# A change to a kernel

A Trainium2 kernel in raw Bass. Each change is traced through the code before it is run; then its result is given, and at the end why.

## The inputs

From the reference program:

~~~python
D_MODEL = 1024
BATCH = 1
SEQ = 512
DEPTH = 1
CHUNK = 64
LEFT_CHUNKS = 8
HEAD_DIM = 64
N_HEADS_A = 8
N_HEADS_B = 8
WIDTH_A = N_HEADS_A * HEAD_DIM
WIDTH_B = N_HEADS_B * HEAD_DIM
MAX_REL = 128
N_REL = 2 * MAX_REL + 1
QUERY_BLOCK = 128
D_FF = 2816
CONV_WIDTH = 3
IN_WIDTH = 3 * WIDTH_A + 3 * WIDTH_B + 2 * D_MODEL
EPS = 1e-6
PLE_DIM = 256
HG_HEADS = 4
HG_DK = 128
HG_DV = 128
HG_KW = HG_HEADS * HG_DK
HG_VW = HG_HEADS * HG_DV
HG_CHUNK = 64
FOX_HEADS = 8
FOX_DH = 64
FOX_W = FOX_HEADS * FOX_DH
FOX_BLOCK = 128
D_FF_2 = ((-(-8 * D_MODEL // 3) + 255) // 256) * 256
OFF_HG_Q = 0
OFF_HG_F = OFF_HG_Q + HG_KW
OFF_HG_I = OFF_HG_F + HG_KW
OFF_HG_G = OFF_HG_I + HG_VW
OFF_FOX_Q = OFF_HG_G + HG_VW
OFF_FOX_K = OFF_FOX_Q + FOX_W
OFF_FOX_V = OFF_FOX_K + FOX_W
OFF_FOX_F = OFF_FOX_V + FOX_W
OFF_GATE = OFF_FOX_F + FOX_HEADS
IN_COLS = OFF_GATE + 2 * D_MODEL
_drawn_inputs = setup_inputs
def setup_inputs(seed=0):
    out = dict(first_inputs(seed))
    for name, value in second_inputs(seed + 1).items():
        if name != "x":
            out[name + "_2"] = value
    return out
def setup_inputs(seed=0):
    import zlib
    import numpy as np
    out = dict(_drawn_inputs(seed))
    spreads = {}
    factors = {'norm1_g': 5.031,
     'q_norm_g': 8.0,
     'k_norm_g': 8.0,
     'rel_bias': 4.553,
     'norm2_g': 3.615,
     'ffn_conv_b': 7.32,
     'norm_mix_g_2': 6.45,
     'hg_lb_logits_2': 8.0,
     'hg_onorm_g_2': 8.0,
     'fox_q_norm_g_2': 21.637,
     'fox_k_norm_g_2': 8.0,
     'norm_ffn_g_2': 18.077,
     'norm_ple_g_2': 64.0,
     'p_2': 2.67,
     'w_ple_gate_2': 3.974,
     'w_ple_proj_2': 2.673}
    for name, (base, spread) in spreads.items():
        noise = np.random.default_rng([zlib.crc32(name.encode()), seed]).standard_normal(out[name].shape)
        drawn = base * np.exp(spread * noise) if base else spread * noise
        out[name] = __import__('jax').numpy.asarray(drawn.astype(out[name].dtype))
    for name, factor in factors.items():
        out[name] = (out[name] * factor).astype(out[name].dtype)
    return out
~~~

## The kernel

This version passes the check below. Parts that the changes do not touch are left out, as marked.

~~~python
import concourse.bass as bass
from concourse import mybir
from contextlib import ExitStack
F32 = mybir.dt.float32
F32R = mybir.dt.float32r
U32 = mybir.dt.uint32
ALU = mybir.AluOpType
ACT = mybir.ActivationFunctionType
AX = mybir.AxisListType
P = 128
S = 512
TB = S // P
D = 1024
DC = D // P
FF = 2816
FC = FF // P
NH = 8
HD = 64
HH = 4
CH = 64
NREL = 257
EPS = 1e-6
NEG = -1e30
SPLIT_SLOTS = 8
RAW_SLOTS = 4
LEVELS = (32, 16, 8, 4, 2, 1)
STEPS = TB * NH
ADDED = 6
LAG = 3
class Phase:
    def __init__(self, name, kc, groups):
        self.name, self.kc, self.groups = name, kc, groups
PHASES = [Phase(*a) for a in (
# ... lines 34 to 39 left out
PH = {}
# ... lines 41 to 46 left out
SLOTS = _slot
OWNER = {name: "adad" for name in ("qB", "kB", "vB", "qA", "kA", "vA", "hi", "fq", "fk", "fv")}
# ... lines 49 to 53 left out
def taken_before(name, g, who):
    total = 0
    for p in PHASES:
        per = OWNER[p.name].count(who)
        if p.name == name:
            return g * per + total if per else total
        total += per * p.groups
    raise KeyError(name)
def previous_group(name, g):
    if g:
        return name, g - 1
    i = PHASES.index(PH[name])
    return (PHASES[i - 1].name, PHASES[i - 1].groups - 1) if i else None
def first_bank(name, g):
    return 4 if (name, g) in (("down1", 0), ("down2", 0), ("pproj", 1)) else 0
def by_tile(name, g):
    return 4 if name in ("out1", "out2", "down1", "down2", "pgate") and g == 1 else 1
def make_schedule():
    s = []
    def run(names, plan=(), fill=True):
        behind = {}
        for at, step in plan:
            behind.setdefault(at, []).append(step)
        n = 0
        for name in names:
            name, _, only = name.partition(":")
            p = PH[name]
            for g in range(p.groups) if not only else [int(only)]:
                for k in range(p.kc):
                    s.append(("slot", name, g, k))
                    if fill and k < p.kc - by_tile(name, g):
                        s.append(("fill", name, g, k))
                    if k == p.kc - 1 and (by_tile(name, g) == 1 or name == "pgate"):
                        s.append(("take", name, g, 0, 4))
                        if fill:
                            s.append(("fill", name, g, k))
                    s.extend(behind.pop(n, ()))
                    n += 1
        assert not behind, behind
    def attention(kind, first, last):
        room = [min(i, STEPS - 1) // NH + 3 for i in range(STEPS + LAG + 3)]
        return [(first + sum(room[:i]) * (last - first + 1) // sum(room), ("att", kind, i))
                for i in range(len(room))]
    def head_norms(q, k, first, first_k):
        tiles = [(at + n, x, n) for x, at in ((q, first), (k, first_k)) for n in range(4)]
        return sorted([(at + 2, ("scale", x, n)) for at, x, n in tiles]
                      + [(at, ("square", x, n)) for at, x, n in tiles], key=lambda x: x[0])
    def residual(name, norm, plan=(), meanwhile=None):
        run([name + ":0"])
        run([name + ":1"], [(1 + j // 2, (what, norm, j)) for j in range(4) for what in ("x_square", "x_add")]
            + list(plan))
        s.extend([("take", name, 1, 0, 1), ("x_square", norm, 4),
                  ("take", name, 1, 1, 2), ("x_square", norm, 5), ("x_add", norm, 4),
                  ("take", name, 1, 2, 3), ("x_square", norm, 6), ("x_add", norm, 5),
                  ("take", name, 1, 3, 4), ("sumsq", norm, 0), ("x_square", norm, 7),
                  ("sumsq", norm, 6), ("sumsq", norm, 7)] + [("warm", norm)] * (meanwhile is None))
        fills = [("fill", name, 1, k) for k in range(PH[name].kc - by_tile(name, 1), PH[name].kc)]
        s.append(("norm", norm, 0))
        if meanwhile:
            run([meanwhile], fill=False)
            name, _, g = meanwhile.partition(":")
            fills += [("fill", name, int(g), k) for k in range(PH[name].kc)]
        s.extend([*fills[:2], ("norm", norm, 1), *fills[2:]])
    s.append(("start",))
    s.extend([("sumsq", 0, 0), ("vec", 0), ("warm", 0), ("norm", 0, 0), ("prefill", 4), ("prefill", 5),
              ("norm", 0, 1), ("prefill", 6), ("prefill", 7)])
    run(["qB", "kB", "vB"], [(16, ("vec", 1))])
    run(["qA", "kA", "vA", "gateB", "branchB", "gateA"],
        attention("B", 0, 23) + head_norms("qA", "kA", 24, 28) + attention("A", 34, 62))
    run(["branchA"])
    residual("out1", 1)
    s.append(("up", "up1"))
    residual("down1", 2, [(4, ("foxw",))])
    levels = []
    for x in range(7):
        levels.append((2 + 3 * x, ("hg_mm", x)))
        if x < 5:
            levels.append((2 + 3 * x, ("hg_prep", x + 1)))
        levels.append((2 + 3 * x, ("hg_merge", x)))
        if x < 5:
            levels.append((2 + 3 * x, ("hg_qk", x + 1)))
    run(["hf", "hq"], [(7, ("hg_decay",)), (15, ("hg_prep", 0)), (15, ("hg_qk", 0))])
    run(["hi", "hg", "fq", "fk", "fv", "gateH", "branchH", "gateF"],
        [(0, ("foxf", 0)), (1, ("foxf", 1)), (5, ("foxf", 2))] + levels
        + [(19 + i, ("hg_scale", i)) for i in range(4)] + [(24, ("hg_kt",))]
        + [(25 + c, ("hg_state", c)) for c in range(7)]
        + [(32 + 2 * p, ("hg_out", p)) for p in range(TB + 1)]
        + head_norms("fq", "fk", 25, 34) + [(42, ("foxc",))]
        + attention("F", 46, 79))
    run(["branchF"])
    residual("out2", 3)
    s.append(("up", "up2"))
    residual("down2", 4, [(4, ("pT",))], "pproj:0")
    run(["pproj:1", "pgate"], [(5 + j, ("xback", j)) for j in range(8)])
    return s
SCHEDULE = make_schedule()
def bank_uses():
    use, count = {}, [0] * 8
    def take(key, bank):
        use[key] = (bank, count[bank])
        count[bank] += 1
    for x in SCHEDULE:
        if x[0] == "start":
            for j in range(4, 8):
                take(("x", j), j)
        elif x[0] in ("vec", "warm"):
            take(x, 5)
        elif x[0] == "sumsq" and x[2] == 0:
            take(("norm", x[1]), 4)
        elif x[0] == "scale":
            take(x, 6)
        elif x[0] == "foxf" and x[1] != 1:
            take(x, 5)
        elif x[0] == "att":
            kind, i = x[1:]
            if i < STEPS:
                take(("sc", kind, i), 4 + i % 2)
            if 0 <= i - LAG < STEPS:
                take(("pt", kind, i - LAG), 6)
            j = i - LAG - 1
            if 0 <= j < STEPS and j % NH == 0:
                take(("out", kind, j // NH), 7)
            j = i - LAG - 2
            if j > 0 and j % NH == 0:
                take(("ot", kind, j // NH - 1), 4 + (i + 1) % 2)
# ... lines 179 to 203 left out
USE = bank_uses()
def square_indices():
    index, n = {}, 0
    for x in SCHEDULE:
        if x[0] == "x_square" and x[2] > 0:
            n += 1
            index[("x_add" if x[2] < ADDED else "sumsq", *x[1:])] = n
        elif x[0] == "square":
            n += 1
            index[("scale", *x[1:])] = n
    return index
SQUARE = square_indices()
CONSUMER = {n: step for step, n in SQUARE.items()}
SUMMED = [step for step in SQUARE if step[0] != "x_add"]
def two_block_kernel(nc, a, out):
    ctx = ExitStack()
    with ctx:
        KB = 1024
# ... lines 222 to 224 left out
        def place(name, shape, dt=F32, offset=None):
            n = 4
            for d in shape[1:]:
                n *= d
            if offset is None:
                offset = at[0]
                at[0] += n + (-n % 64)
            return nc.alloc_sbuf_tensor_at(name, shape, dt, offset=offset)
# ... lines 233 to 245 left out
        vec = place("vec", [P, 53 + 176])
        qk_gain = place("qk_gain", [P, 2])
        lb = place("lb", [P, 6, HH])
# ... lines 249 to 261 left out
        U = at[0]
        assert U + 112 * KB <= nc.sbuf_usable_end, (U, nc.sbuf_usable_end)
        def u(name, kb, shape, dt=F32):
            return place(name, shape, dt, offset=U + kb * KB)
# ... lines 266 to 270 left out
        vrows = u("vrows", 16, [P, 3, P])
# ... lines 272 to 281 left out
        after = [u(f"after{i}", 84 + 2 * i, [P, S]) for i in range(2)]
# ... lines 283 to 296 left out
        state = u("state", 0, [P, NH, S])
# ... lines 298 to 301 left out
        ptok = u("ptok", 100, [P, TB, 256])
        pT_hi = u("pT_hi", 88, [P, 2, S], F32R)
        pT_lo = u("pT_lo", 92, [P, 2, S], F32R)
        pproj = u("pproj", 0, [P, 8, S])
        xback = u("xback", 48, [P, 8, S])
        otok = u("otok", 32, [P, 8, S])
        ps = [ctx.enter_context(nc.psum_tensor(f"bank{i}", [P, S], F32)) for i in range(8)]
        bias_dram = nc.dram_tensor("bias_ext", (NH, 640), F32, kind="Internal").ap()
        c_dram = nc.dram_tensor("c_neg", (NH, S), F32, kind="Internal").ap()
        def sem(name):
            return ctx.enter_context(nc.semaphore(name))
        raw_full = [sem(f"raw_full{i}") for i in range(RAW_SLOTS)]
        hi_full, lo_full = sem("hi_full"), sem("lo_full")
        slot_used = sem("slot_used")
        tile_done = sem("tile_done")
        taken = {"a": sem("taken_act"), "d": sem("taken_dve")}
        act_seq, dve_seq, pool_seq = sem("act_seq"), sem("dve_seq"), sem("pool_seq")
        bank_free = {b: sem(f"bank_free{b}") for b in range(4, 8)}
        const_ready = sem("const_ready")
        const_dve = sem("const_dve")
        x_full = [sem(f"x_full{tb}") for tb in range(TB)]
        gain_full = sem("gain_full")
        vec_full, rb_full, bias_full, small_full = (sem(n) for n in (
            "vec_full", "rb_full", "bias_full", "small_full"))
        vec_done, x_odd, rb_ready, scratch_full = (sem(n) for n in (
            "vec_done", "x_odd", "rb_ready", "scratch_full"))
        xt_done = sem("xt_done")
        x_ready = sem("x_ready")
        sq_ready, sq_used = sem("sq_ready"), sem("sq_used")
        added = sem("added")
        diag_ready, x_sums = sem("diag_ready"), sem("x_sums")
        x_mean, rstd_ready = sem("x_mean"), sem("rstd_ready")
        hf_ready, hhi_ready = sem("hf_ready"), sem("hhi_ready")
        hlo_ready = [sem("hlo_even"), sem("hlo_odd")]
        qkrs_ready = sem("qkrs_ready")
        qk_ready = {n: sem(f"{n}_ready") for n in ("qA", "kA", "fq", "fk")}
        A = {}
        for kind in "BAF":
            A[kind] = {n: sem(f"{n}{kind}") for n in (
                "sc_done", "s_ready", "p_ready", "tr_done", "pv_done", "ot_ready", "ot_done",
                "yhi", "ylo", "keep_ready", "beta_ready", "after_ready")}
        mix_ready, mixhi_ready, mixlo_ready = sem("mix_ready"), sem("mixhi_ready"), sem("mixlo_ready")
        up_sem = {n: {k: sem(f"{n}_{k}") for k in (
            "first", "conv1", "conv2", "silu", "prod", "hi", "lo")} for n in ("up1", "up2")}
        hgs = {n: sem(f"hg_{n}") for n in (
            "lb", "lb_exp", "fg", "k", "log", "b", "diff", "exp", "Q", "K", "lev_done", "merged", "zero",
            "eb", "el", "kt_done", "kt", "u_done", "state", "o_done", "o_sq", "o_ms", "o_rs",
            "o_tok", "ot_done", "y", "yhi", "ylo", "scale", "kd")}
        ff = {n: sem(f"fox_{n}") for n in (
            "w_hi", "w_lo", "mm", "x", "l", "c", "ct", "saved", "rows")}
        p_full, p_done, p_hi, p_lo = (sem(n) for n in ("p_full", "p_done", "p_hi", "p_lo"))
        xback_done, xback_ready = sem("xback_done"), sem("xback_ready")
        out_ready, out_full = sem("out_ready"), sem("out_full")
        def gate(name, j):
            return sig[name][j // 4][:, j % 4, :]
        def of_level(lev, t):
            if lev == 6:
                return t
            m = LEVELS[lev]
            return t.rearrange("p (n w) -> p n w", w=2 * m)[:, :, m:]
        def in_query_order(name, n, bank):
            if name != "qA":
                return qk1[name][:, n, :], bank
            return (qk1[name][:, n, :].rearrange("p (b t) -> p b t", t=P)[:, :, ::-1],
                    bank.rearrange("p (b t) -> p b t", t=P))
        def x_out(e, odd, copy):
            for j in (4 + odd, odd, 2 + odd, 6 + odd):
                e.wait_ge(xt_done, j + 1)
                copy(xT[:, j, :], ps[j][:, :])
                if j >= 4:
                    e.nop().then_inc(bank_free[j], 1)
        def h_rest(e, norm, j):
            e.wait_ge(hhi_ready, norm * DC + j + 1)
            e.tensor_tensor(h_lo[:, j, :], work[j % 2][:, :], h_hi[:, j, :].bitcast(F32), ALU.subtract).then_inc(hlo_ready[j % 2], 1)
        def h_done(e, norm, j):
            e.wait_ge(hlo_ready[j % 2], (norm * DC + j) // 2 + 1)
        def kinds(kind):
            return {"B": ("qB", "kB", "vB", yB), "A": ("qA", "kA", "vA", yA), "F": ("fq", "fk", "fv", yF)}[kind]
        def slots_used(e, name, g, k):
            p = PH[name]
            if k == p.kc - 1:
                e.wait_ge(tile_done, (g + (p.group0 + 1)) * 4)
            else:
                before = p.slot0 - p.group0
                e.wait_ge(slot_used, g * (p.kc - 1) + (before + k + 1))
        def tile_ready(e, name, g, n):
            e.wait_ge(tile_done, g * 4 + (PH[name].group0 * 4 + n + 1))
        def tile_taken(e, name, g, n):
            who = OWNER[name][n]
            e.wait_ge(taken[who], taken_before(name, g, who) + (OWNER[name][:n + 1].count(who)))
        def bank_wait(e, key):
            b, n = USE[key]
            if n:
                e.wait_ge(bank_free[b], n)
            return ps[b]
        def source(name, k, cols):
            r = slice(k * P, (k + 1) * P)
            win = {"qA": 0, "kA": 512, "vA": 1024, "qB": 1536, "kB": 2048, "vB": 2560,
                   "gateA": 3072, "gateB": 4096}
            win2 = {"hq": 0, "hf": 512, "hi": 1024, "hg": 1536, "fq": 2048, "fk": 2560, "fv": 3072,
                    "gateH": 3592, "gateF": 4616}
            rest = {"branchA": "w_branch_a", "branchB": "w_branch_b", "out1": "w_out",
                    "down1": "w_ffn_down", "branchH": "w_branch_a_2", "branchF": "w_branch_b_2",
                    "out2": "w_out_2", "down2": "w_ffn_down_2", "pgate": "w_ple_gate_2",
                    "pproj": "w_ple_proj_2"}
            if name == "up1":
                w = a["w_ffn_up"][0].rearrange("k (t c) -> k t c", t=2)
                return [(slice(0, 512), w[r, :, bass.ds(cols * 256, 256)])]
            if name == "up2":
                return [(slice(0, 256), a["w_ffn_gate_2"][0][r, bass.ds(cols * 256, 256)]),
                        (slice(256, 512), a["w_ffn_up_2"][0][r, bass.ds(cols * 256, 256)])]
            if name in win:
                w, c0 = a["w_in"][0], win[name]
            elif name in win2:
                w, c0 = a["w_in_2"][0], win2[name]
            else:
                w, c0 = a[rest[name]][0], 0
            return [(slice(0, 512), w[r, c0 + cols * 512:c0 + (cols + 1) * 512])]
        block = ctx.enter_context(nc.Block())
        @block.sync
        def _(e):
            for tb in range(TB):
                e.dma_start(xtok[:, tb, :], a["x"][0, tb * P:(tb + 1) * P, :]).then_inc(x_full[tb], 16)
            e.dma_start(vrows[0:8, 0, :], a["norm1_g"].rearrange("a (r c) -> (a r) c", c=P)).then_inc(gain_full, 16)
            def small_loads():
                gains = ("norm1_g", "norm2_g", "norm_mix_g_2", "norm_ffn_g_2", "norm_ple_g_2")
                for i, n in enumerate(gains):
                    if i:
                        yield e.dma_start(vrows[8 * i:8 * i + 8, 0, :], a[n].rearrange("a (r c) -> (a r) c", c=P)).then_inc(vec_full, 16)
                for i, n in enumerate(("q_norm_g", "k_norm_g", "fox_q_norm_g_2", "fox_k_norm_g_2")):
                    yield e.dma_start(vrows[40 + i:41 + i, 0, :].rearrange("a (t c) -> a t c", t=2),
                                a[n][:, None, :].to_broadcast([1, 2, HD])).then_inc(vec_full, 16)
                yield e.dma_start(vrows[44:45, 0, :], a["hg_onorm_g_2"]).then_inc(vec_full, 16)
                yield e.dma_start(vrows[45:53, 0, :], a["hg_lb_logits_2"].rearrange("a (r c) -> (a r) c", c=P)).then_inc(vec_full, 16)
                cw = a["ffn_conv_w"][0].rearrange("t (r c) -> t r c", c=P)
                for t in range(3):
                    row = 44 * (t % 2)
                    yield e.dma_start(vrows[row:row + 44, 1 + t // 2, :], cw[t]).then_inc(vec_full, 16)
                yield e.dma_start(vrows[44:88, 2, :], a["ffn_conv_b"][0].rearrange("(r c) -> r c", c=P)).then_inc(vec_full, 16)
                yield e.dma_start(rb[:, :], a["rel_bias"][0]).then_inc(rb_full, 16)
                yield e.dma_start(fbias[:, :], a["fox_f_bias_2"].rearrange("a h -> h a")).then_inc(small_full, 16)
                with nc.allow_non_contiguous_dma(reason="eight columns of the fused input projection"):
                    yield e.dma_start(wf_raw[:, :, :], a["w_in_2"][0][:, 3584:3592].rearrange("(k p) c -> p k c", p=P)).then_inc(small_full, 16)
            small = small_loads()
            def load(name, g, k, s):
                pos = (PH[name].slot0 + (g * PH[name].kc if isinstance(g, int) else 0) + k)
                if not (isinstance(g, int) and pos < RAW_SLOTS):
                    e.wait_ge(hi_full, s - (RAW_SLOTS - 1))
                    e.wait_ge(lo_full, s - (RAW_SLOTS - 1))
                pos %= RAW_SLOTS
                parts = source(name, k, g)
                for cols, src in parts:
                    dst = w_raw[:, pos, cols]
                    if name == "up1":
                        dst = dst.rearrange("p (t c) -> p t c", t=2)
                    e.dma_start(dst, src).then_inc(raw_full[pos], 32 // len(parts))
            for i, p in enumerate(PHASES):
                if p.name in ("up1", "up2"):
                    with e.Fori(0, p.groups) as g:
                        for k in range(p.kc):
                            load(p.name, g, k, g * p.kc + (p.slot0 + k))
                else:
                    for g in range(p.groups):
                        for k in range(p.kc):
                            load(p.name, g, k, p.slot0 + g * p.kc + k)
# ... lines 467 to 483 left out
        def _(e):
            seq = [0]
            def link(ins):
                seq[0] += 1
                ins.then_inc(pool_seq, 1)
                e.wait_ge(pool_seq, seq[0])
            def lo(pos, s):
                e.wait_ge(hi_full, s + 1)
                e.tensor_tensor(w_lo[:, pos % SPLIT_SLOTS, :], w_raw[:, pos % RAW_SLOTS, :],
                                w_hi[:, pos % SPLIT_SLOTS, :].bitcast(F32), ALU.subtract).then_inc(lo_full, 1)
# ... lines 494 to 515 left out
            for x in SCHEDULE:
# ... lines 517 to 534 left out
                elif x[0] == "att" and x[1] == "B" and 0 <= x[2] - 1 < STEPS:
                    i, n = x[2] - 1, ((x[2] - 1) // NH + 1) * P
                    e.wait_ge(A["B"]["beta_ready"], i + 1)
                    e.wait_ge(A["B"]["after_ready"], i + 1)
                    w = work[i % 4]
                    e.tensor_tensor(w[:, 0:n], w[:, 0:n], after[i % 2][:, 0:n], ALU.mult).then_inc(A["B"]["p_ready"], 1)
                elif x[0] == "hg_decay":
                    e.wait_ge(x_ready, 3 * DC)
                    e.memset(hK[:, :, :], 0.0).then_inc(hgs["zero"], 1)
                elif x[0] == "hg_qk":
                    m = LEVELS[x[1]]
                    k_, e_, o_ = (t[:, :, :].rearrange("p h (n w) -> p (h n) w", w=2 * m)[:, :, 0:m] for t in (hk, hE, hK))
                    e.wait_ge(hgs["zero"], 1)
                    e.wait_ge(hgs["exp"], x[1] + 1)
                    if x[1]:
                        e.wait_ge(hgs["lev_done"], HH * x[1])
                    e.tensor_tensor(o_, k_, e_, ALU.mult).then_inc(hgs["K"], 1)
        def tokens_of(y, kind, qb):
            first = qb * P
            if kind == "A":
                return y[:, :, first + P - 1:(first - 1 if first else None):-1]
            return y[:, :, first:first + P]
        def att_act(e, kind, i):
            a_, ring = A[kind], work[i % 4]
            n = (i // NH + 1) * P
            if i < STEPS and kind == "B":
                e.wait_ge(a_["s_ready"], i + 1)
                if i >= 2:
                    e.wait_ge(a_["after_ready"], i - 1)
                e.activation(keep[i % 2][:, 0:n], ring[:, 0:n], ACT.Sigmoid, scale=-1.0).then_inc(a_["keep_ready"], 1)
                e.activation(ring[:, 0:n], ring[:, 0:n], ACT.Sigmoid).then_inc(a_["beta_ready"], 1)
            elif i < STEPS:
                k = 0 if kind == "A" else 1
                e.wait_ge(a_["s_ready"], i + 1)
                e.activation(ring[:, 0:n], ring[:, 0:n], ACT.Exp, scale=-1.0 if kind == "A" else 1.0,
                             bias=mneg[:, k, i:i + 1], accum_out=rsum[:, k, i:i + 1]).then_inc(a_["p_ready"], 1)
            j = i - LAG - 2
            if j > 0 and j % NH == 0:
                qb = j // NH - 1
                e.wait_ge(a_["ot_done"], qb + 1)
                b, use = USE[("ot", kind, qb)]
                y = kinds(kind)[3]
                e.activation(tokens_of(y[0], kind, qb), ps[b][:, :].rearrange("p (c t) -> p c t", c=4),
                             ACT.Copy).then_inc(a_["yhi"], 1)
        def pt_out(e, kind, j, copy):
            a_ = A[kind]
            n = (j // NH + 1) * P
            e.wait_ge(a_["tr_done"], j + 1)
            if j >= 2:
                e.wait_ge(a_["pv_done"], j - 1)
            b, use = USE[("pt", kind, j)]
            copy(work[4 + j % 2][:, 0:n], ps[b][:, 0:n]).then_inc(bank_free[b], 1)
        def conv_col(tap, tile, half):
            return bass.ds(tile + (53 + 44 * tap + FC * half), 1) if not isinstance(tile, int) else \
                slice(53 + 44 * tap + FC * half + tile, 54 + 44 * tap + FC * half + tile)
        def up_act(e, name, hi):
            p, q = PH[name], up_sem[name]
            def group(g, u_):
# ... lines 593 to 597 left out
                if name == "up1":
                    for n in range(4):
# ... lines 600 to 602 left out
                        e.activation(acc[:, n, :], ps[banks + n][:, :], ACT.Identity,
                                     bias=vec[:, conv_col(3, g * 2 + n % 2, n // 2)],
                                     scale=vec[:, conv_col(2, g * 2 + n % 2, n // 2)]).then_inc(q["first"], 1)
                    for n in range(2):
                        e.wait_ge(taken["d"], taken_before(name, g, "d") + n + 1)
# ... lines 608 to 620 left out
        def up_groups(e, p, group):
            group(0, 0)
            group(1, 1)
            with e.Fori(1, p.groups // 2) as it:
                group(it * 2, 0)
                group(it * 2 + 1, 1)
            group(p.groups - 1, 0)
        @block.scalar
        def _(e):
            seq = [0]
            def link(ins):
                seq[0] += 1
                ins.then_inc(act_seq, 1)
                e.wait_ge(act_seq, seq[0])
            def hi(pos, s, name=None, g=None, k=None):
                r = pos % RAW_SLOTS
                e.wait_ge(raw_full[r], (s - pos) * (32 // RAW_SLOTS) + 32 * (pos // RAW_SLOTS + 1))
                if name:
                    slots_used(e, name, g, k)
                e.activation(w_hi[:, pos % SPLIT_SLOTS, :], w_raw[:, r, :], ACT.Copy).then_inc(hi_full, 1)
            table = [None]
            def uses(name):
                if table[0] != name:
                    e.preload_act_table_set(name + "_and_others")
                table[0] = name
            sq_n = [0]
            def squares_used(n):
                step = CONSUMER[n]
                if step[0] == "x_add":
                    e.wait_ge(added, step[2] + ADDED * (step[1] - 1) + 1)
                else:
                    e.wait_ge(sq_used, SUMMED.index(step) + 1)
            def square(src):
                n = sq_n[0]
                sq_n[0] += 1
                if n >= 2:
                    squares_used(n - 1)
                e.activation(sq_ring[n % 2][:, :], src, ACT.Square).then_inc(sq_ready, 1)
            for x in SCHEDULE:
# ... lines 660 to 683 left out
                elif what == "norm":
                    if x[2] == 0:
# ... lines 686 to 691 left out
                        e.nop().then_inc(bank_free[4], 1)
                        e.activation(work[2][:, :], work[3][:, :], ACT.Exp, scale=-0.5).then_inc(rstd_ready, 1)
                    for j in range(4 * x[2], 4 * x[2] + 4):
                        e.wait_ge(hf_ready, x[1] * DC + j + 1)
                        e.activation(h_hi[:, j, :], work[j % 2][:, :], ACT.Copy).then_inc(hhi_ready, 1)
                elif what == "take":
# ... lines 698 to 702 left out
                    for n in range(first, end):
# ... lines 704 to 707 left out
                        if name in ("qB", "kB", "qA", "kA", "fq", "fk"):
                            o, i_ = in_query_order(name, n, bank)
                            e.activation(o, i_, ACT.Copy, scale=HD ** -0.5 if name == "qB" else 1.0).then_inc(taken["a"], 1)
                        elif name in vtok:
                            e.activation(vtok[name][:, n, :], bank, ACT.Copy).then_inc(taken["a"], 1)
# ... lines 713 to 724 left out
                    if name in ("branchA", "branchF"):
                        for n in range(4):
                            j = 4 * g + n
                            e.wait_ge(mix_ready, (DC if name == "branchF" else 0) + j + 1)
                            e.activation(h_hi[:, j, :], gate("gateA" if name == "branchA" else "gateF", j), ACT.Copy).then_inc(mixhi_ready, 1)
                elif what == "square":
                    tile_taken(e, x[1], 0, x[2])
                    square(qk1[x[1]][:, x[2], :])
                elif what == "scale":
# ... lines 734 to 743 left out
                    e.nop().then_inc(bank_free[b], 1)
                    e.activation(t[:, :], t[:, :], ACT.Exp, scale=-0.5).then_inc(qkrs_ready, 1)
                elif what == "att":
                    uses("sigmoid" if x[1] == "B" else "natural_log_exp")
# ... lines 748 to 829 left out
                    e.tensor_scalar(o, i_, HD ** -0.5 if name == "qB" else 1.0, None,
                                    ALU.mult).then_inc(taken["d"], 1)
# ... lines 832 to 860 left out
                    e.tensor_tensor(h_lo[:, j, :], gate("gateA" if name == "branchA" else "gateF", j),
                                    h_hi[:, j, :].bitcast(F32), ALU.subtract).then_inc(mixlo_ready, 1)
        def att_dve(e, kind, i, link):
# ... lines 864 to 880 left out
            if i < STEPS:
# ... lines 882 to 885 left out
                if kind == "B":
# ... lines 887 to 889 left out
                    e.nop().then_inc(bank_free[b], 1)
                    e.nop().then_inc(a_["s_ready"], 1)
                elif kind == "A":
                    if i == 0:
# ... lines 894 to 898 left out
                    e.nop().then_inc(bank_free[b], 1)
                    e.nop().then_inc(a_["s_ready"], 1)
                else:
                    if i == 0:
# ... lines 903 to 906 left out
                    link(e.tensor_tensor(ring[:, n - P:n], ring[:, n - P:n], causal[:, :], ALU.add))
                    e.tensor_reduce(mneg[:, 1, i:i + 1], ring[:, 0:n], axis=AX.X, op=ALU.max, negate=True).then_inc(a_["s_ready"], 1)
            j = i - LAG - 1
            if 0 <= j < STEPS and j % NH == NH - 1:
                q = j // NH
                e.wait_ge(a_["pv_done"], j + 1)
                if q:
                    e.wait_ge(a_["ot_done"], q)
                b, use = USE[("out", kind, q)]
                o3 = work[6][:, :].rearrange("p (h d) -> p h d", h=NH)
# ... lines 917 to 924 left out
                e.nop().then_inc(bank_free[b], 1)
                e.nop().then_inc(a_["ot_ready"], 1)
            j = i - LAG - 2
            if j > 0 and j % NH == 0:
                q = j // NH - 1
                e.wait_ge(a_["yhi"], q + 1)
                b, use = USE[("ot", kind, q)]
                y = kinds(kind)[3]
                link(e.tensor_tensor(tokens_of(y[1], kind, q), ps[b][:, :].rearrange("p (c t) -> p c t", c=4),
                                     tokens_of(y[0], kind, q).bitcast(F32), ALU.subtract))
                e.nop().then_inc(bank_free[b], 1)
                e.nop().then_inc(a_["ylo"], 1)
        def up_dve(e, name):
            p, q = PH[name], up_sem[name]
# ... lines 939 to 969 left out
        def hg_dve(e, x, link):
            blocks = lambda t, w: t[:, :, :].rearrange("p h (n w) -> p (h n) w", w=w)
            if x[0] == "hg_decay":
                e.wait_ge(hgs["lb_exp"], 1)
                link(e.tensor_tensor(lb[:, 3, :], lb[:, 1, :], lb[:, 2, :], ALU.add))
                link(e.reciprocal(lb[:, 3, :], lb[:, 3, :]))
# ... lines 976 to 981 left out
                link(e.tensor_scalar(hk[:, :, :], hE[:, :, :], -1.0, 1.0, ALU.mult, ALU.add))
                e.nop().then_inc(hgs["fg"], 1)
                e.wait_ge(hgs["log"], 1)
                for h in range(HH):
                    ins = e.tensor_tensor_scan(hb[:, h, :], chunk_start[:, :], hE[:, h, :], 0.0, ALU.mult, ALU.add)
                link(ins)
                link(e.memset(hS[:, :, :], 0.0))
            elif x[0] == "hg_prep":
# ... lines 990 to 996 left out
                link(e.tensor_tensor(e_[:, :, m:], b_[:, :, m:], mid, ALU.subtract))
                e.nop().then_inc(hgs["diff"], 1)
            elif x[0] == "hg_qk":
                lev, m = x[1], LEVELS[x[1]]
                q_, e_, Q_ = (blocks(t, 2 * m) for t in (hq, hE, hQ))
                e.wait_ge(hgs["exp"], lev + 1)
                if lev:
                    e.wait_ge(hgs["lev_done"], HH * lev)
                else:
                    e.wait_ge(hgs["zero"], 1)
                    tile_taken(e, "hq", 0, 3)
                e.tensor_tensor(Q_[:, :, m:], q_[:, :, m:], e_[:, :, m:], ALU.mult).then_inc(hgs["Q"], 1)
            elif x[0] == "hg_merge":
                lev = x[1]
                for h in range(HH):
                    b, use = USE[("lev", lev, h)]
                    e.wait_ge(hgs["lev_done"], HH * lev + h + 1)
                    e.wait_ge(const_ready, 2)
                    mask = of_level(lev, level_mask[:, lev, :].bitcast(U32))[:, None]
# ... lines 1016 to 1018 left out
            elif x[0] == "hg_scale":
                last = lambda t: blocks(t, CH)[:, :, CH - 1:CH]
                if x[1] == 0:
                    e.wait_ge(hgs["lev_done"], HH * 6)
                    e.tensor_tensor(blocks(hK, CH), last(hb).to_broadcast([P, HH * S // CH, CH]), blocks(hb, CH), ALU.subtract).then_inc(hgs["kd"], 1)
                elif x[1] == 1:
                    e.wait_ge(hgs["eb"], 1)
                    e.tensor_tensor(hQ[:, :, :], hq[:, :, :], hE[:, :, :], ALU.mult).then_inc(hgs["scale"], 1)
                elif x[1] == 2:
                    e.tensor_copy(decay[:, :, :].rearrange("p h c -> p (h c)")[:, :, None], last(hE)).then_inc(hgs["scale"], 1)
                else:
                    e.wait_ge(hgs["el"], 1)
                    e.tensor_tensor(hK[:, :, :], hK[:, :, :], hk[:, :, :], ALU.mult).then_inc(hgs["scale"], 1)
            elif x[0] == "hg_state":
                c = x[1]
                b, use = USE[("st", c)]
                e.wait_ge(hgs["u_done"], c + 1)
                if c == 0:
                    link(e.tensor_copy(state[:, 1, :], ps[b][:, :]))
# ... lines 1038 to 1043 left out
                e.nop().then_inc(bank_free[b], 1)
                e.nop().then_inc(hgs["state"], 1)
            elif x[0] == "hg_out":
                if x[1] < TB:
                    pr = x[1]
                    b, use = USE[("ho", pr)]
                    e.wait_ge(hgs["o_sq"], pr + 1)
                    e.tensor_reduce(hstat[:, pr, 0, :], work[0][:, :].rearrange("p (h v) -> p h v", h=HH), axis=AX.X, op=ALU.add).then_inc(hgs["o_ms"], 1)
                    e.wait_ge(hgs["o_rs"], pr + 1)
                    if pr:
                        e.wait_ge(hgs["ot_done"], pr)
                    link(e.tensor_tensor(work[1][:, :].rearrange("p (h v) -> p h v", h=HH), ps[b][:, :].rearrange("p (h v) -> p h v", h=HH),
                                         hstat[:, pr, 2, :][:, :, None].to_broadcast([P, HH, P]), ALU.mult))
                    e.nop().then_inc(bank_free[b], 1)
                    e.nop().then_inc(hgs["o_tok"], 1)
                if x[1] > 0:
                    pr = x[1] - 1
                    b, use = USE[("hot", pr)]
                    e.wait_ge(hgs["ot_done"], pr + 1)
                    tile_taken(e, "hg", 0, 3)
                    c = slice(pr * P, (pr + 1) * P)
# ... lines 1065 to 1068 left out
                    e.nop().then_inc(hgs["y"], 1)
                    e.wait_ge(hgs["yhi"], pr + 1)
                    e.tensor_tensor(yH[1][:, :, c], w3, yH[0][:, :, c].bitcast(F32), ALU.subtract).then_inc(hgs["ylo"], 1)
        @block.vector
        def _(e):
            seq = [0]
            def link(ins):
                seq[0] += 1
                ins.then_inc(dve_seq, 1)
                e.wait_ge(dve_seq, seq[0])
            for x in SCHEDULE:
# ... lines 1080 to 1096 left out
                elif what == "vec":
# ... lines 1098 to 1112 left out
                    e.tensor_tensor(lb[:, 1, :], vec[:, 45:49], lb[:, 0, :], ALU.subtract)
                    e.tensor_tensor(lb[:, 2, :], vec[:, 49:53], lb[:, 0, :], ALU.subtract).then_inc(hgs["lb"], 1)
                elif what == "norm":
                    if x[2] == 0:
                        e.wait_ge(rstd_ready, x[1] + 1)
                    gain = 8 * x[1]
                    def scaled(j):
                        if j >= 2:
                            h_done(e, x[1], j - 2)
                        e.scalar_tensor_tensor(out=work[j % 2][:, :], in0=xT[:, j, :], scalar=vec[:, gain + j:gain + j + 1],
                                               in1=work[2][:, :], op0=ALU.mult, op1=ALU.mult).then_inc(hf_ready, 1)
# ... lines 1124 to 1176 left out
                    e.nop().then_inc(p_lo, 1)
                elif what == "xback":
                    j = x[1]
                    b, use = USE[x]
                    e.wait_ge(xback_done, j + 1)
                    link(e.tensor_copy(xback[:, j, :], ps[b][:, :]))
                    e.nop().then_inc(bank_free[b], 1)
                    e.nop().then_inc(xback_ready, 1)
        def att_pe(e, kind, i):
            a_ = A[kind]
            qn, kn, vn, _ = kinds(kind)
            j = i - LAG - 1
            if 0 <= j < STEPS:
                qb, h = divmod(j, NH)
                if h == 0:
                    bank_wait(e, ("out", kind, qb))
                if j == 0:
                    tile_taken(e, vn, 0, 2)
                    tile_taken(e, vn, 0, 3)
                b, use = USE[("pt", kind, j)]
                e.wait_ge(bank_free[b], use + 1)
                for c in range(qb + 1):
                    mm = e.matmul(ps[7][:, h * HD:(h + 1) * HD], work[4 + j % 2][:, c * P:(c + 1) * P],
                                  vtok[vn][:, c, h * HD:(h + 1) * HD], start=c == 0, stop=c == qb)
                mm.then_inc(a_["pv_done"], 1)
            j = i - LAG
            if 0 <= j < STEPS:
                bank = bank_wait(e, ("pt", kind, j))
                e.wait_ge(a_["p_ready"], j + 1)
                for c in range(j // NH + 1):
                    mm = e.transpose(bank[:, c * P:(c + 1) * P], work[j % 4][:, c * P:(c + 1) * P], ident[:, :])
                mm.then_inc(a_["tr_done"], 1)
            if i < STEPS:
                qb, h = divmod(i, NH)
                if i == 0:
                    if kind == "B":
                        for nm in (qn, kn, vn):
                            tile_taken(e, nm, 0, 2)
                            tile_taken(e, nm, 0, 3)
                    else:
                        e.wait_ge(qk_ready[qn], 4)
                        e.wait_ge(qk_ready[kn], 4)
                r = slice(64 * (h % 2), 64 * (h % 2) + 64)
                n = (qb + 1) * P
                bank = bank_wait(e, ("sc", kind, i))
                e.matmul(bank[:, 0:n], qk1[qn][r, h // 2, qb * P:n], qk1[kn][r, h // 2, 0:n], start=True, stop=True).then_inc(a_["sc_done"], 1)
            j = i - LAG - 2
            if j > 0 and j % NH == 0:
                q = j // NH - 1
                bank = bank_wait(e, ("ot", kind, q))
                e.wait_ge(a_["ot_ready"], q + 1)
                for c in range(4):
                    mm = e.transpose(bank[:, c * P:(c + 1) * P], work[6][:, c * P:(c + 1) * P], ident[:, :])
                mm.then_inc(a_["ot_done"], 1)
        @block.tensor
        def _(e):
            def operand(name, k):
                if name.startswith("branch"):
                    y = {"B": yB, "A": yA, "H": yH, "F": yF}[name[-1]]
                    return y[0][:, k, :], y[1][:, k, :]
                if name.startswith("down"):
                    return g_hi[:, k, :], g_lo[:, k, :]
                if name == "pproj":
                    return pT_hi[:, k, :], pT_lo[:, k, :]
                return h_hi[:, k, :], h_lo[:, k, :]
            norm_of = {"qB": 0, "kB": 0, "vB": 0, "qA": 0, "kA": 0, "vA": 0, "gateB": 0, "gateA": 0,
                       "up1": 1, "hq": 2, "hf": 2, "hi": 2, "hg": 2, "fq": 2, "fk": 2, "fv": 2,
                       "gateH": 2, "gateF": 2, "up2": 3, "pgate": 4}
            def activations_ready(name, g, k):
                first = isinstance(g, int) and g == 0
                if not first:
                    return
                if name in norm_of and name in ("qB", "up1", "hf", "up2", "pgate"):
# ... lines 1250 to 1254 left out
                elif name.startswith("branch") and k == 0:
                    if name == "branchH":
                        e.wait_ge(hgs["ylo"], TB)
                    else:
                        e.wait_ge(A[name[-1]]["ylo"], TB)
                elif name == "pproj" and k == 0:
                    e.wait_ge(p_lo, 1)
            def tile_products(name, g, k, banks, n):
                p = PH[name]
                pos = (p.slot0 + (g * p.kc if isinstance(g, int) else 0) + k) % SPLIT_SLOTS
                x_hi, x_lo = operand(name, k)
                c = slice(n * P, (n + 1) * P)
                if name in ("vB", "vA", "fv", "hi", "pproj", "pgate"):
                    ops = [(x_hi[:, c], w_lo[:, pos, :]), (x_lo[:, c], w_hi[:, pos, :]), (x_hi[:, c], w_hi[:, pos, :])]
                else:
                    ops = [(w_lo[:, pos, c], x_hi), (w_hi[:, pos, c], x_lo), (w_hi[:, pos, c], x_hi)]
                for i, (l, r) in enumerate(ops):
                    mm = e.matmul(ps[banks + n][:, :], l, r, start=k == 0 and i == 0, stop=k == p.kc - 1 and i == 2)
                return mm
# ... lines 1274 to 1291 left out
            for x in SCHEDULE:
# ... lines 1293 to 1307 left out
                elif what == "vec":
                    bank = bank_wait(e, x)
                    e.wait_ge(*((gain_full, 16), (vec_full, 16 * 14))[x[1]])
                    for i, n, c in (((0, 8, 0),), ((0, 53, 0), (1, 88, 53), (2, 88, 141)))[x[1]]:
                        mm = e.transpose(bank[:, c:c + n], vrows[0:n, i, :], ident[0:n, 0:n])
# ... lines 1313 to 1344 left out
                    def group(g, u_):
                        def check(n):
                            if isinstance(g, int) and g == 0:
                                tile_taken(e, *previous_group(name, 0), n)
                            elif isinstance(g, int) and g == 1:
                                b, use = USE[(name, 4 + n)]
                                e.wait_ge(bank_free[b], use)
                            else:
                                tile_taken(e, name, g - 2, n)
                        for k in range(p.kc):
                            slot(name, g, k, 4 * u_, check)
# ... lines 1356 to 1375 left out
                elif what == "hg_mm":
# ... lines 1377 to 1381 left out
                    for h in range(HH):
                        bank = bank_wait(e, ("lev", lev, h))
                        for pr in range(TB):
                            c = slice(pr * P, (pr + 1) * P)
                            mm = e.matmul(of_level(lev, bank[:, c]), k_[:, h, c], of_level(lev, q_[:, h, c]), start=True, stop=True)
                        mm.then_inc(hgs["lev_done"], 1)
                elif what == "hg_kt":
                    e.wait_ge(hgs["scale"], 3)
                    for h in range(HH):
                        bank = bank_wait(e, ("kt", h))
                        for pr in range(TB):
                            c = slice(pr * P, (pr + 1) * P)
                            mm = e.transpose(bank[:, c], hK[:, h, c], ident[:, :])
                        mm.then_inc(hgs["kt_done"], 1)
                elif what == "hg_state":
                    c = x[1]
# ... lines 1398 to 1405 left out
                    for h in range(HH):
                        mm = e.matmul(bank[:, h * P:(h + 1) * P], hKt[r, h, pr * P:(pr + 1) * P], hv[r, pr, h * P:(h + 1) * P],
                                      start=True, stop=True)
                    mm.then_inc(hgs["u_done"], 1)
                elif what == "hg_out":
                    if x[1] < TB:
                        pr = x[1]
                        bank = bank_wait(e, ("ho", pr))
                        e.wait_ge(hgs["state"], min(2 * pr + 1, 7))
                        for h in range(HH):
                            v = slice(h * P, (h + 1) * P)
                            e.matmul(bank[:, v], hS[:, h, pr * P:(pr + 1) * P], hv[:, pr, v], start=True, stop=False, skip_group_check=True)
                            for half in range(2):
                                c = 2 * pr + half
                                if c:
                                    mm = e.matmul(bank[64 * half:64 * half + 64, v], hQ[:, h, c * CH:(c + 1) * CH], state[:, c, v],
                                                  start=False, stop=True, skip_group_check=True)
                        mm.then_inc(hgs["o_done"], 1)
                    if x[1] > 0:
                        pr = x[1] - 1
                        bank = bank_wait(e, ("hot", pr))
                        e.wait_ge(hgs["o_tok"], pr + 1)
                        for h in range(HH):
                            mm = e.transpose(bank[:, h * P:(h + 1) * P], work[1][:, h * P:(h + 1) * P], ident[:, :])
                        mm.then_inc(hgs["ot_done"], 1)
                elif what == "pT":
                    e.wait_ge(p_full, 16)
# ... lines 1433 to 1443 left out
_INS = ['x', 'norm1_g', 'w_in', 'q_norm_g', 'k_norm_g', 'rel_bias', 'w_branch_a', 'w_branch_b', 'w_out',
# ... lines 1445 to 1448 left out
def kernel(**inputs):
# ... lines 1450 to 1454 left out
    for name in _INS:
        v = np.ascontiguousarray(inputs[name])
        arrays[f"in_{name}"] = v
        aps[name] = nc.dram_tensor(f"in_{name}", v.shape, mybir.dt.from_np(v.dtype), kind="ExternalInput").ap()
    out = nc.dram_tensor("out_x", (1, S, D), F32, kind="ExternalOutput").ap()
# ... lines 1460 to 1463 left out
~~~

## The check

Each version is built for the chip and then run in the instruction-level simulator with its race detector on. The run must end, and the outputs must be finite and agree with the reference within bounds. A version can fail by a data race, a semaphore race, a deadlock, NaN or inf, wrong values, a read of memory that it has not written, or a refusal by the build. The simulator fills memory that was never written with NaN and refuses most reads of bytes that still belong to an earlier tile.

## Change 1, to the kernel above

~~~diff
--- before.py
+++ after.py
@@ -117,9 +117,8 @@
     s.append(("start",))
     s.extend([("sumsq", 0, 0), ("vec", 0), ("warm", 0), ("norm", 0, 0), ("prefill", 4), ("prefill", 5),
               ("norm", 0, 1), ("prefill", 6), ("prefill", 7)])
-    run(["qB", "kB", "vB"], [(16, ("vec", 1))])
-    run(["qA", "kA", "vA", "gateB", "branchB", "gateA"],
-        attention("B", 0, 23) + head_norms("qA", "kA", 24, 28) + attention("A", 34, 62))
+    run(["qB", "kB", "vB", "qA", "kA", "vA", "gateB", "branchB", "gateA"],
+        [(16, ("vec", 1))] + attention("B", 22, 47) + head_norms("qA", "kA", 48, 52) + attention("A", 58, 86))
     run(["branchA"])
     residual("out1", 1)
     s.append(("up", "up1"))
~~~

### Trace

1. The diff, in order.
   - The two `run` calls over `qB, kB, vB` and `qA, ..., gateA` become one, so the slot counter `n` no longer restarts at `qA`.
   - `("vec", 1)` keeps index 16.
   - `attention("B", 0, 23)` becomes `attention("B", 22, 47)`.
   - Head norms go from 24, 28 to 48, 52, and attention A from 34..62 to 58..86.
   - Touched are step order in `SCHEDULE`, banks 4 to 7 through `bank_uses`, and waits on `taken`, `tile_done` and `bank_free`. No buffer, shape or operand changes.

2. Slot positions. `D = 1024` gives 8 K-tiles for a projection, and each of `qB`, `kB`, `vB` fills 512 columns, one group. Thus `qB` takes n = 0..7, `kB` 8..15, `vB` 16..23, and `qA` starts at 24. The `PHASES` rows are left out, but the old plan agrees: old B attention over 0..23 spanned `qA, kA, vA`, and head norms began at 24. Old index 0 corresponds to new 24, old 24 to 48, old 34 to 58 and old 62 to 86. Every item moves by 24 except the start of B attention, which lands at 22 rather than 24.

3. Does the merged run exceed its slots? It has 24 + 24 + 16 (`gateB`) + 8 (`branchB`, 4 K-tiles and 2 groups) + 16 (`gateA`) = 88, indices 0..87. The last A step is placed below 87, so `assert not behind` holds.

4. Placement of the B steps. `room` has 32 + 3 + 3 = 38 entries: 8 threes, 8 fours, 8 fives and 14 sixes, total 180. Position is `first + sum(room[:i]) * 26 // 180`. i = 0: 22. i = 1: 22 + 78//180 = 22. i = 2: 22 + 156//180 = 22. i = 3: 22 + 234//180 = 23. A middle trip, i = 16: 22 + 56*26//180 = 30. The last, i = 37: 22 + 174*26//180 = 47. Steps 0, 1 and 2 therefore sit behind slot 22.

5. Order emitted around there. For n = 22 (`vB`, k = 6) the loop appends `("slot", "vB", 0, 6)`, then a fill. The condition `k == p.kc - 1` is false, so no take is appended. Next, `s.extend(behind.pop(n, ()))` adds `("att", "B", 0)`, 1 and 2. Only after them come `("slot", "vB", 0, 7)` and `("take", "vB", 0, 0, 4)`.

6. Does attention step 0 need V already? In `att_pe`, `i == 0` with `kind == "B"` runs `for nm in (qn, kn, vn)` with `tile_taken(e, nm, 0, 2)` and `tile_taken(e, nm, 0, 3)`, where `vn` is `vB`. With owner string "adad" and `vB` third after `qB` and `kB`, `taken_before` is 2 + 2 = 4 for each engine. Tile 2 asks `taken["a"] >= 6`; tile 3 asks `taken["d"] >= 6`. The takes scheduled before it, `qB` and `kB`, leave each counter at 4.

7. Who could raise it from 4 to 6? Only the `vB` take on the scalar and vector engines. Their printed guard form is `tile_ready`, waiting `tile_done` at `g * 4 + group0 * 4 + n + 1`. The call inside the take is partly left out, but it reads accumulated banks and `stop=k == p.kc - 1 and i == 2` in `tile_products` puts the closing product at k = 7. That slot comes later in the tensor engine's stream than the blocking wait. The Trainium skill's architecture page says each engine has its own instruction stream and program counter, synchronised by semaphores; nothing lets a later slot pass a blocked wait in that stream.

8. Can the scalar or vector engine reach the take another way? They walk the same `SCHEDULE`. In `att_act` for B, step 0 waits `s_ready >= 1`, which the vector engine posts after `sc_done`, and `sc_done` comes from the score matmul after the blocked wait. Thus they stop before the take as well. The cycle closes twice: tensor waits for the `vB` take, while the take's engines wait for tensor's scores and its final V slot.

9. Remaining places. `("vec", 1)` remains behind n = 16, before any B score, so bank 5's numbering still follows step order. Head norms at 48 and 52 and A attention at 58 keep their old relation to `qA, kA, vA`. `bank_uses` is derived from the new order, so counts follow it. No separate fault is visible.

10. Forecast: the tensor engine blocks in B attention step 0 on `taken["a"] >= 6` with the counter at 4, on every schedule. No race is needed first, and the run never ends.

Verdict before the run: it deadlocks (chance of passing: 2 in 100).

### Result

The version deadlocked.

~~~text
DeadlockException: Deadlock detected!
simulate(): machine quiescent with 10 timeline(s) still parked — deadlock:
  Core 0: DVE waits for PE, PE waits for ACT, ACT waits for DVE.
  The program has branches, so an instruction said to be still to come may never run.
  Core 0: DVE is stuck at I-5157 (TensorTensor, kernel.py:888): sc_doneB (Sem150) is 0 and must be >= 1. PE I-8175 (Matmult, kernel.py:1221) would add 1, but comes 1 instruction after I-8174, where PE is stuck; 31 more instructions would add to it.
  Core 0: PE is stuck at I-8174 (EventSemaphore, just before kernel.py:1221): taken_act (Sem108) is 4 and must be >= 6. ACT I-2514 (Activation, kernel.py:711) would add 1, but comes 7 instructions after I-2504, where ACT is stuck; 81 more instructions would add to it.
  Core 0: ACT is stuck at I-2504 (Activation, kernel.py:563): s_readyB (Sem151) is 0 and must be >= 1. DVE I-5160 (EventSemaphore, just before kernel.py:876) would add 1, but comes 2 instructions after I-5157, where DVE is stuck; 31 more instructions would add to it.
  Core 0: SP is stuck at I-271 (EventSemaphore, just before kernel.py:456): hi_full (Sem104) is 31 and must be >= 32. ACT I-2519 (Act
~~~

## Trying a fix

Steps 5 to 8 found this. PE at I-8174 has `taken_act` (Sem108) at 4 and needs 6; ACT at I-2504 and DVE at I-5157 wait on `s_readyB` and `sc_doneB`, both 0. Starting at index 22 puts score step 0 before the `vB` take; index 23 follows it.

~~~diff
--- before.py
+++ after.py
@@ -119,5 +119,5 @@
               ("norm", 0, 1), ("prefill", 6), ("prefill", 7)])
     run(["qB", "kB", "vB", "qA", "kA", "vA", "gateB", "branchB", "gateA"],
-        [(16, ("vec", 1))] + attention("B", 22, 47) + head_norms("qA", "kA", 48, 52) + attention("A", 58, 86))
+        [(16, ("vec", 1))] + attention("B", 23, 47) + head_norms("qA", "kA", 48, 52) + attention("A", 58, 86))
     run(["branchA"])
     residual("out1", 1)
~~~

At n = 23 `run` appends the `vB` slot with k = 7, its take and its fill before the planned steps, so both `taken` counters can reach 6. The merged run and a start before `qA` remain. The last B step stays at 23 + 174*25//180 = 47, before the head norms. Middle steps move slightly against the projection slots, but bank counts follow the schedule. The left-out buffer placements are a small remaining risk. Chance of passing: 93 in 100.

The patched version passed the check.

The pass confirms that B attention may start behind index 23, in the merged run and before `qA`; the patched version was not run on a chip. The patch cures the fault: the producers now precede the wait. It gives up the placement of steps 0 to 2 ahead of slot 23. Dropping `vn` from the `i == 0` loop is another place, since `j == 0` waits for V.

## Why change 1 failed

The rule is in the code: a blocking wait may not stand ahead of its only producers when their streams are in order and each is itself held behind that wait. The Trainium skill's architecture page gives each engine its own stream, synchronised only by semaphores, so a chip would hang too (not run). Before the change, the first `run` call ended with the `vB` take and its fill, so every B attention step came after them.

The trace in hindsight. The forecast was right. Steps 4 to 8 decided it, and the run that failed bears them out.

Step 2 is false in "Every item moves by 24 except the start of B attention". Inner B steps move by other amounts too: step 16 goes from 56 * 24 // 180 = 7 to 30, a shift of 23. The verdict does not depend on it.

Step 7 rested partly on the left-out take and slot bodies, and step 2 on the left-out `PHASES` rows. The first result settles that the next increment of `taken_act` is ACT I-2514, 7 instructions behind the wait that holds ACT, and that PE was held before its score matmul. That suffices for the cycle; whether the take also waits for slot 23 rests on the left-out lines. That run did not reach the later steps that step 9 passed over; the patched version, with the head norms and A attention at the same indices, ran through them and passed.

To carry over. When a schedule entry moves ahead of a projection's take, check every wait in its first step, including waits for operands used only later, against the counts reached by takes scheduled before it on each engine.
